# A change to a kernel

A Trainium2 kernel in Tile. Each change is traced through the code before it is run; then its result is given, and at the end why.

## The inputs

From the reference program:

~~~python
D_MODEL = 1024
BATCH = 1
SEQ = 128
DEPTH = 2
DEC_BATCH = 1
DEC_SEQ = 512
PAST_LEN = 128
GRID_W = 64
D_MIX = D_MODEL
M_HEADS = 4
M_DK = 32
M_DV = 64
G_HEADS = 4
G_DK = 32
G_DV = 64
G_RANK = 16
G_TAU = 16.0
A_HEADS = 8
A_DNOPE = 64
A_DROPE = 32
A_DV = 64
A_DQ = 256
A_DC = 128
A_SCALE = (A_DNOPE + A_DROPE) ** -0.5
CHUNK = 64
Q_BLOCK = 128
ROPE_BASE = 10000.0
FFN_HIDDEN = ((8 * D_MODEL + 3 * 256 - 1) // (3 * 256)) * 256
ALPHA = (2 * DEPTH) ** 0.25
BETA = (8 * DEPTH) ** -0.25
IN_SPLITS = (M_HEADS * M_DK, M_HEADS * M_DK, M_HEADS * M_DV, M_HEADS * M_DV, 4 * M_HEADS,
             G_HEADS * G_DK, G_HEADS * G_DK, G_HEADS * G_DV, G_HEADS * G_DV, 2 * G_RANK,
             A_DQ, A_DC, A_DROPE)
IN_COLS = sum(IN_SPLITS)
kernel_name = 'hybrid_mlstm_gla_mla_diffusion_step'
~~~

The reference program's inputs, by name, type and shape:

~~~text
x_prompt: float32 [1, 128, 1024]
x_sample: float32 [1, 512, 1024]
state_mlstm_C: float32 [1, 2, 2, 4, 32, 64]
state_mlstm_n: float32 [1, 2, 2, 4, 32]
state_mlstm_m: float32 [1, 2, 2, 4]
state_gla_S: float32 [1, 2, 2, 4, 32, 64]
cache_mla_ckv: float32 [1, 2, 128, 128]
cache_mla_krope: float32 [1, 2, 128, 32]
c: float32 [1, 1024]
c_ctx: float32 [1024]
w_ada: float32 [2, 1024, 6144]
b_ada: float32 [2, 6144]
w_in: float32 [2, 1024, 2000]
m_gate_b: float32 [2, 16]
m_norm_g: float32 [2, 256]
g_w2: float32 [2, 2, 16, 128]
g_b2: float32 [2, 2, 128]
g_norm_g: float32 [2, 256]
a_q_norm_g: float32 [2, 256]
a_kv_norm_g: float32 [2, 128]
a_w_uq: float32 [2, 256, 768]
a_w_ukv: float32 [2, 128, 1024]
w_out: float32 [2, 1024, 1024]
ln1_g: float32 [2, 1024]
ln1_b: float32 [2, 1024]
w_ffn_gate: float32 [2, 1024, 2816]
w_ffn_up: float32 [2, 1024, 2816]
w_ffn_down: float32 [2, 2816, 1024]
ln2_g: float32 [2, 1024]
ln2_b: float32 [2, 1024]
~~~

## The kernel

This version passes the check below. Parts that the changes do not touch are left out, as marked.

~~~python
import numpy as np
import concourse.bass as bass
import concourse.tile as tile
from concourse import mybir
F32 = mybir.dt.float32
F32R = mybir.dt.float32r
U8 = mybir.dt.uint8
AF = mybir.ActivationFunctionType
ALU = mybir.AluOpType
AX = mybir.AxisListType
PSUM = bass.MemoryType.PSUM
DRAM = bass.MemoryType.DRAM
L = 2
D = 1024
NT = 5
# ... lines 16 to 19 left out
ASC = 96 ** -0.5
CHUNKS = (8, 7, 7)
LEVELS = (64, 32, 16, 8, 4, 2, 1)
NSEG = len(LEVELS) + 2
GN = (256, 384)
GO = (0, 256)
# ... lines 26 to 28 left out
def build(nc, tc, I, O, dbg=None, layers=L, stop=None):
    V, S, P, T = nc.vector, nc.scalar, nc.gpsimd, nc.tensor
    def dma(out, in_):
        return nc.sync.dma_start(out=out, in_=in_)
    def pool(name, bufs=1, **kw):
        return tc.tile_pool(name=name, bufs=bufs, reuse_waits="tile", **kw)
    def act(out, in_, f, **kw):
        return S.activation(out=out, in_=in_, func=f, **kw)
    def tt(out, a, b, op, e=V):
        return e.tensor_tensor(out=out, in0=a, in1=b, op=op)
    def ts(out, a, s1, s2, o0, o1=None, e=V):
        if o1 is None:
            return e.tensor_scalar(out, a, s1, None, op0=o0)
        return e.tensor_scalar(out, a, s1, s2, op0=o0, op1=o1)
    def stt(out, a, s, b, o0, o1, e=V):
        return e.scalar_tensor_tensor(out=out, in0=a, scalar=s, in1=b, op0=o0, op1=o1)
    def mm(out, lhsT, rhs, start=True, stop=True):
        return T.matmul(out, lhsT, rhs, start=start, stop=stop)
    def mm3(out, a, b, start, stop):
        mm(out, a[0], b[0], start, False)
        mm(out, a[0], b[1], False, False)
        mm(out, a[1], b[0], False, stop)
# ... lines 51 to 54 left out
        return S.add_instruction(mybir.InstLoadActFuncSet(name=nc.get_next_instruction_name(), act_func_set_id=k))
    ADD, SUB, MUL, MAX, MIN = ALU.add, ALU.subtract, ALU.mult, ALU.max, ALU.min
# ... lines 57 to 63 left out
    def psum(name, **tags):
        st = ExitStack()
        p = st.enter_context(tc.tile_pool(name=name, bufs=1, space=PSUM, reuse_waits="tile"))
# ... lines 67 to 71 left out
    def pt(t, name):
        p, n, w = ring[t]
        return p.tile([128, 512] if w == 1 else [128, w, 512], F32, tag=t, bufs=n, name=name)
    def pa(name="pa"):
        return pt("a", name)
    def pb(name="pb"):
        return pt("b", name)
    def pq(name="pq"):
        return pt("q", name)
    RAW, SPL, TAIL = 4, 3, 2
    def raw(name="raw"):
        return wp.tile([128, 1024], F32, tag="raw", bufs=RAW, name=name)
    def wsplit(src, n=1024, own=None):
        r = raw()
        dma(r[:, :n] if len(src.shape) == 2 else
            r[:, :n].rearrange("p (a b) -> p a b", a=src.shape[1]), src)
        p, tag, bufs = own or (wp, "w", SPL)
        h = p.tile([128, 1024], F32R, tag=tag + "h", bufs=bufs, name="wh")
        l = p.tile([128, 1024], F32R, tag=tag + "l", bufs=bufs, name="wl")
        act(h[:, :n], r[:, :n], AF.Copy)
        tt(l[:, :n], r[:, :n], h[:, :n].bitcast(F32), SUB)
        return h, l
    ident = cst.tile([128, 128], F32, name="ident")
    dma(ident, I["c_ident"])
    ones = cst.tile([128, 1], F32, name="ones")
# ... lines 97 to 101 left out
    wseg = cst.tile([128, 2, NSEG * 128], F32R, name="wseg")
    def late_constants():
        dma(maskT, I["c_mask"])
        lvf = raw("lvf")[:, :160].rearrange("p (a b) -> p a b", a=5)
# ... lines 106 to 108 left out
        for d in range(2):
            V.tensor_copy(expd[:, d].rearrange("p (h x) -> p h x", h=4),
                          ident[0:64, 32 * d:32 * d + 4].unsqueeze(2).to_broadcast([64, 4, 32]))
        for d in range(2):
            for a in range(0, NSEG * 128, 576):
                r = raw()
                dma(r[:, :576], I["c_wseg"][:, d, a:a + 576])
                V.tensor_copy(wseg[:, d, a:a + 576], r[:, :576])
    cT = cst.tile([128, 8, 2], F32, name="cT")
    dma(cT, I["cT"])
    scT = cst.tile([128, 8, 32], F32, name="scT")
    V.memset(scT, 0.0)
    act(scT[:, :, 0:2], cT, AF.Silu)
    tc.keep_in_program_order(load_set(EXP_LN_SET))
    grow = dram.tile([L, 2, 2, 1024], F32, name="grow")
    xsp = dram.tile([NT, 128, 1024], F32, name="xsp")
# ... lines 125 to 152 stand in the diff
            T.transpose(tr[:, b * 128:(b + 1) * 128], rows[:, b * 128:(b + 1) * 128], ident)
        trv = tr.rearrange("p (b j c) -> p b j c", b=4, j=4)
        parts = {0: ((0, 0), (1, 2)), 1: ((2, 2),), 2: ((3, 0),)}[grp]
        for part, j0 in parts:
            V.tensor_copy(mt[:, part].rearrange("p (j b) c -> p b j c", j=2), trv[:, :, j0:j0 + 2, 0:2])
        if grp:
            j0 = 0 if grp == 1 else 2
            for j in range(2):
                dma(grow[l, grp - 1, :, j * 512:(j + 1) * 512], rows[32 * (j0 + j):32 * (j0 + j) + 2, :])
        yield
    lngb = {}
    def affine(l, which, ln):
        mt = modT[l]
        A = cst.tile([128, 8, 2], F32, tag="affA", bufs=2, name="affA")
        B = cst.tile([128, 8, 2], F32, tag="affB", bufs=2, name="affB")
        sh, sc = mt[:, 2 * which], mt[:, 2 * which + 1]
        ts(A, sc, 1.0, None, ADD)
        if ln is None:
            V.tensor_copy(B, sh)
        else:
            g = cst.tile([128, 2, 8], F32, tag="lnfm", bufs=2, name="lnfm")
            dma(g, I["ln_fm"][ln[0], :, 2 * ln[1]:2 * ln[1] + 2, :])
            gg = g[:, 0].unsqueeze(2).to_broadcast([128, 8, 2])
            bb = g[:, 1].unsqueeze(2).to_broadcast([128, 8, 2])
            tt(B, A, bb, MUL)
            tt(B, B, sh, ADD)
# ... lines 179 to 183 left out
    def to_hT(z, t, AB, hT, tmp_pool):
        g, o = tcol(t)
        c = 0 if t == 0 else 1
        A, B = AB
        for hf in range(2):
            tr = pb("hTt")
# ... lines 190 to 193 left out
            for j in range(4):
                k = hf * 4 + j
                if j % 2:
                    act(tmp[:, j], tr[:, j * 128:(j + 1) * 128], AF.Identity, scale=A[:, k, c:c + 1], bias=B[:, k, c:c + 1])
                else:
                    ts(tmp[:, j], tr[:, j * 128:(j + 1) * 128], A[:, k, c:c + 1], B[:, k, c:c + 1], MUL, ADD)
            h, l = hT[g]
            act(h[:, hf * 4:hf * 4 + 4, o:o + 128], tmp, AF.Copy)
            tt(l[:, hf * 4:hf * 4 + 4, o:o + 128], tmp, h[:, hf * 4:hf * 4 + 4, o:o + 128].bitcast(F32), SUB)
    def rstd_small(out, a, tp, eps, n):
        pr = a.shape[0]
        ae = tp.tile([128, n], F32, tag=f"rs_a{n}", bufs=2, name="rs_a")[:pr]
        y = tp.tile([128, n], F32, tag=f"rs_y{n}", bufs=2, name="rs_y")[:pr]
        t1 = tp.tile([128, n], F32, tag=f"rs_t{n}", bufs=2, name="rs_t")[:pr]
        ts(ae, a, eps, None, ADD)
        act(y, ae, AF.Ln)
        act(y, y, AF.Exp, scale=-0.5)
        tt(t1, y, y, MUL)
        stt(t1, t1, -0.5, ae, MUL, MUL)
        stt(out, t1, 1.5, y, ADD, MUL)
    def hsplit(h, l, src):
        act(h, src, AF.Copy)
        tt(l, src, h.bitcast(F32), SUB)
    def first_units(l):
        return [(I["w_inM"][l], 112), (I["w_inA"][l, 3], 128), (I["w_inA"][l, 4], 128)]
    def mixer(l, hT, adas, pm0, ws=None):
# ... lines 220 to 232 stand in the diff
        gn = pp.tile([128, 512], F32, name="gn")
        dma(gn, I["gn"][l:l + 1, :].to_broadcast([128, 512]))
        b2 = pp.tile([128, 256], F32, name="b2")
        dma(b2, I["g_b2"][l:l + 1, :].to_broadcast([128, 256]))
        gw2 = pp.tile([96, 256], F32, name="gw2")
        dma(gw2[64:96, :], I["g_w2"][l])
        ksc = pp.tile([128, 8], F32, name="ksc")
        def weave(n):
            for _ in range(n):
                next(adas, None)
        def a_tile(src, M, evac, n=1024, wv=0, w=None, gs=(0, 1)):
            weave(wv)
            wh, wl = w or wsplit(src, n)
            wh = wh[:, :n].rearrange("p (k m) -> p k m", k=8)
            wl = wl[:, :n].rearrange("p (k m) -> p k m", k=8)
            for g in gs:
                acc = pa("acc")
                h, lo = hT[g]
                for k in range(8):
                    mm3(acc[:M, :GN[g]], (wh[:, k], wl[:, k]), (h[:, k], lo[:, k]), k == 0, k == 7)
                evac(acc[:M, :GN[g]], slice(GO[g], GO[g] + GN[g]))
        def b_quarter(q, evac, wv=0):
            ws = []
            for u in range(2):
                weave(wv)
                ws.append(wsplit(I["w_inB"][l, q, u]))
# ... lines 259 to 300 left out
        for dst, src, r in ((I_, 96, 0), (F_, 100, 0), (I_, 104, 32), (F_, 108, 32)):
# ... lines 302 to 307 left out
        act(e_, e_, AF.Ln, bias=1.0)
# ... lines 309 to 352 left out
        for i, (src, sc) in enumerate(((I_, -1.0), (e_, KSC), (eg, 1.0))):
            tr = pb("tokT")
# ... lines 355 to 378 left out
        for t in range(NT):
            tr = pb("kT")
# ... lines 381 to 405 left out
        for t in range(NT):
# ... lines 407 to 419 left out
            for p in range(2):
                sq = pq("qk")
# ... lines 422 to 427 left out
            for d in range(2):
# ... lines 429 to 434 left out
                act(hr[:, d], o[:, :260].rearrange("p (h v) -> p h v", h=4), AF.Copy)
            dn = mp.tile([128, 2, 4, 1], F32, tag="dn", bufs=2, name="dn")
            stt(dn, hr[:, :, :, 64:65], -1.0, hr[:, :, :, 64:65], MUL, MAX)
            tt(dn, dn, tok[:, 2, t].unsqueeze(3), MAX)
            V.reciprocal(dn, dn)
            hs = mp.tile([128, 4, 64], F32, tag="hs", bufs=2, name="hs")
            tt(hr[:, :, :, 0:64], hr[:, :, :, 0:64], dn.to_broadcast([128, 2, 4, 64]), MUL)
            tt(hs, hr[:, 0, :, 0:64], hr[:, 1, :, 0:64], ADD)
            mean = mp.tile([128, 4], F32, tag="mean", bufs=2, name="mean")
            V.tensor_reduce(mean, hs, AX.X, ADD)
            ts(mean, mean, -1.0 / 64, None, MUL)
            hc = mouts[t] = pp.tile([128, 4, 64], F32, tag="hc", bufs=NT, name="hc")
            tt(hc, hs, mean.unsqueeze(2).to_broadcast([128, 4, 64]), ADD)
            act(hs, hc, AF.Square)
            V.tensor_reduce(ssq[:, t, 0], hs, AX.X, ADD)
        m1.close()
        b_quarter(1, lambda acc, t: act(gv[:, t, :], acc, AF.Copy), wv=2)
        def evs(dst, sc=1.0):
            return lambda a, c: act(dst[:, c], a, AF.Copy, scale=sc)
        a_tile(I["w_inA"][l, 5], 128, evs(qg, KSC), wv=2)
        a_tile(I["w_inA"][l, 6], 128, evs(kg), wv=2)
        g1 = ExitStack()
        gp = g1.enter_context(pool(f"gla{l}"))
        At, qh, kh = {}, {}, {}
        Stt, Sc = {}, {}
        for d in range(2):
# ... lines 461 to 489 stand in the diff
                    mm(ep[:, :384], lgh[:, d * 128:(d + 1) * 128], w, True, False)
# ... lines 491 to 499 stand in the diff
            V.tensor_copy(totd[:, t, 0:1], E[0][:, 7, 127:128])
            V.tensor_copy(totd[:, t, 1:2], E[1][:, 7, 0:1])
            tr = pb("khT")
# ... lines 503 to 510 stand in the diff
                k_, q_ = kg[:, c], qg[:, c]
                tt(v(Xk[:, i], 0), v(E[0][:, i], 0), v(k_, 0), MUL, e=P)
# ... lines 513 to 519 stand in the diff
                for hh in range(2):
                    h = 2 * p + hh
                    r = slice(32 * h, 32 * h + 32)
                    mm(lv[0:64, hh, 0:64], Xk[r, 0, 0:64], Xq[r, 0, 64:128])
                    mm(lv[64:128, hh, 0:64], Xk[r, 0, 64:128], Xq[r, 0, 0:64])
                    for b in range(4):
                        o = slice(32 * b, 32 * b + 32)
                        ob = slice(32 * (b ^ 1), 32 * (b ^ 1) + 32)
                        mm(lv[o, hh, 64:96], Xk[r, 1, o], Xq[r, 1, ob])
                        for i in range(2, 7):
                            mm(lv[o, hh, 32 + 32 * i:64 + 32 * i], Xk[r, i, o], Xq[r, i, o])
                        oc = slice(t * 128 + 32 * b, t * 128 + 32 * b + 32)
# ... lines 532 to 538 stand in the diff
                                      lv[:, :, 96 + 32 * i:128 + 32 * i])
                for b in range(4):
                    o = slice(32 * b, 32 * b + 32)
# ... lines 542 to 612 stand in the diff
                U = pb("U2")
                for h in range(4):
                    mm(U[32 * h:32 * h + 32, 0:64], kh[t][:, d, 32 * h:32 * h + 32], gv[:, t, 64 * h:64 * h + 64])
                if j == 0:
                    V.tensor_copy(Sout[:, d], U[:, 0:64])
                else:
# ... lines 619 to 636 stand in the diff
            act(sqr, go, AF.Square)
            V.tensor_reduce(ssq[:, t, 1], sqr, AX.X, ADD)
            rs = gp.tile([128, 8], F32, tag="rs8", bufs=2, name="rs8")
            a8 = gp.tile([128, 8], F32, tag="a8", bufs=2, name="a8")
            ts(a8, ssq[:, t].rearrange("p a b -> p (a b)"), 1.0 / 64, None, MUL)
            rstd_small(rs, a8, gp, 1e-6, 8)
            for i, src in enumerate((mouts[t], go)):
                for h in range(4):
                    stt(src[:, h], src[:, h], rs[:, 4 * i + h:4 * i + h + 1], gate[i, t][:, 64 * h:64 * h + 64], MUL, MUL)
# ... lines 646 to 651 stand in the diff
            for k in range(4):
                T.transpose(tr[:, k * 128:(k + 1) * 128], mixs[k // 2, t][:, (k % 2) * 128:(k % 2) * 128 + 128], ident)
            g, of = tcol(t)
            mh, ml = mixT[g]
            act(mh[:, 0:4, of:of + 128], tr.rearrange("p (k x) -> p k x", k=4), AF.Copy)
            tt(ml[:, 0:4, of:of + 128], tr.rearrange("p (k x) -> p k x", k=4),
               mh[:, 0:4, of:of + 128].bitcast(F32), SUB)
        g1.close()
        persist.close()
        pm.close()
# ... lines 662 to 713 stand in the diff
        def proj(p):
            for hh in range(2):
                Qs[2 * p + hh] = [ap.tile([96, 640], F32R, tag=f"Q{j}", bufs=3, name="Qh") for j in range(2)]
            for hh in range(2):
                h = 2 * p + hh
                for j in range(2):
                    dma(Qs[h][j][64:96, :].bitcast(F32), qr[h // 4][j][32 * (h % 4):32 * (h % 4) + 32, :].bitcast(F32))
            for g in range(2):
                acc, c = q_acc(p, g, pa("qacc"))
                for hh in range(2):
                    q = Qs[2 * p + hh]
                    hsplit(q[0][0:64, c], q[1][0:64, c], acc[64 * hh:64 * hh + 64])
            w = slice(p * 128, (p + 1) * 128)
            for cc in range(2):
                acc = pa("kacc")
                c = slice(cc * 384, (cc + 1) * 384)
                mm3(acc[:, :384], (wkv[0][:, w], wkv[1][:, w]), (ckv[0][:, c], ckv[1][:, c]), True, True)
                for hh in range(2):
                    k = Kt[(2 * p + hh) % 3]
                    hsplit(k[0][0:64, c], k[1][0:64, c], acc[64 * hh:64 * hh + 64, :384])
        def scores(h):
            q, k = Qs[h], Kt[h % 3]
            for t in range(1, NT):
                sp = pq("sp")
                for cc in range(2):
# ... lines 739 to 748 stand in the diff
            sp = pb("spp")
            for hh in range(2):
                h = 2 * p + hh
                q, k = Qs[h], Kt[h % 3]
# ... lines 753 to 764 stand in the diff
                T.transpose(tr[:, (t - 1) * 128:t * 128], Ps[h, t][:, kt * 128:(kt + 1) * 128], ident)
            PT = ap.tile([128, 512], F32, tag="PT", bufs=6, name="PT")
            if kt % 2:
                V.tensor_copy(PT, tr)
            else:
                act(PT, tr, AF.Copy)
# ... lines 771 to 800 stand in the diff
            show(f"att{p}", on)
            for g in range(2):
                mh, ml = mixT[g]
                hsplit(mh[:, 4 + p], ml[:, 4 + p], on[:, GO[g]:GO[g] + GN[g]])
        proj(0)
        scores(0)
        for p in range(4):
            scores(2 * p + 1)
            prompt_scores(p)
            PA = [ptile(2 * p, kt) for kt in range(NT)]
            if p < 3:
                proj(p + 1)
                scores(2 * p + 2)
# ... lines 814 to 819 stand in the diff
    def b_form(units, lhs, nk, evac, own=None):
        tl = [pa("accd") for _ in range(NT)]
        tail = len(units) - TAIL - (2 if own else 0)
        held = []
        for ui, (src, ks) in enumerate(units):
            wh, wl = wsplit(src, 512 * len(ks), own if own and tail <= ui < tail + 2 else None)
            if ui >= tail:
                held.append((wh, wl, ks))
                continue
            for i, k in enumerate(ks):
                c = slice(512 * i, 512 * i + 512)
                for t in range(NT):
                    mm3(tl[t], lhs(k, t), (wh[:, c], wl[:, c]), k == 0, False)
        for t in range(NT):
            for wh, wl, ks in held:
                for i, k in enumerate(ks):
                    c = slice(512 * i, 512 * i + 512)
                    mm3(tl[t], lhs(k, t), (wh[:, c], wl[:, c]), k == 0, k == nk - 1)
            evac(tl[t], t)
    def norm_rows(fp, x, t, st):
        mv = fp.tile([128, 2], F32, tag="mv", bufs=2, name="mv")
        V.bn_aggr(mv, st)
        rs = fp.tile([128, 1], F32, tag="lrs", bufs=2, name="lrs")
        rstd_small(rs, mv[:, 1:2], fp, 1e-5, 1)
        nb = fp.tile([128, 1], F32, tag="lnb", bufs=2, name="lnb")
        stt(nb, mv[:, 0:1], -1.0, rs, MUL, MUL)
        act(x, x, AF.Identity, scale=rs, bias=nb)
    def tail_half(l, mixT, xsrc, adas):
        fs = psum(f"ps_f{l}", a=(6, 1), b=(2, 1)) if l or layers == 1 else psum(f"ps_f{l}", a=(5, 1), b=(2, 1), c=(1, 1))
        fp = fs.enter_context(pool(f"ffn{l}"))
        arp[0] = fp
# ... lines 851 to 862 left out
            def f(acc, t):
                c = slice(hf * 512, hf * 512 + 512)
                tmp = fp.tile([128, 512], F32, tag="etmp", bufs=2, name="etmp")
                tt(tmp, acc, gt[:, 0 if t == 0 else 1, c], MUL)
                if first:
                    stt(x[t][:, c], x[t][:, c], ALPHA, tmp, MUL, ADD)
                else:
                    tt(x[t][:, c], x[t][:, c], tmp, ADD)
                if stats is not None:
                    V.bn_stats(stats[t][:, hf], x[t][:, c])
# ... lines 873 to 886 left out
        AB = affine(l, 1, (l, 0))
        hh = hT_tiles()
# ... lines 889 to 896 left out
        for hf in range(2):
# ... lines 898 to 907 left out
        for ci, nm_ in enumerate(CHUNKS):
# ... lines 909 to 949 left out
            if last:
                tc.keep_in_program_order(load_set(EXP_LN_SET))
                if l + 1 < layers:
                    AB = affine(l + 1, 0, (l, 1))
# ... lines 954 to 982 left out
    for t in range(NT):
        r = p0.tile([128, 1024], F32, tag="xrow", bufs=NT, name="xrow")
        dma(r, xin(t))
        for hf in range(2):
            tr = pb("hTt")
# ... lines 988 to 994 left out
    for hf in range(2):
        acc = pq("ada")
        bias = p0.tile([64, 512], F32, tag="adab", bufs=2, name="adab")
# ... lines 998 to 1005 left out
        rows = p0.tile([64, 512], F32, tag="adar", bufs=2, name="adar")
# ... lines 1007 to 1045 left out
def _consts():
# ... lines 1047 to 1072 left out
    c["c_rope"] = np.stack([np.tile(cos, (4, 1)), np.tile(sin, (4, 1))], 1)
    return c
def layout(x):
# ... lines 1076 to 1082 left out
    sp = np.cumsum((128, 128, 256, 256, 16, 128, 128, 256, 256, 32, 256, 128, 32))[:-1]
    mq, mk, mv, mo, mg, gq, gk, gv, gg, ga, acq, ackv, akr = np.split(w, sp, axis=2)
# ... lines 1085 to 1092 left out
    o["w_inB"] = np.stack([a.reshape(L, 2, 4, 128, 256).transpose(0, 1, 3, 2, 4).reshape(L, 2, 128, 1024)
                           for a in (mv, gv, mo, gg)], 1)
    gb = np.zeros((L, 64, 2), f)
# ... lines 1096 to 1099 left out
    o["gn"] = np.concatenate([x["m_norm_g"], x["g_norm_g"]], 1)
    w2 = np.zeros((L, 32, 256), f)
# ... lines 1102 to 1104 left out
    o["g_b2"] = x["g_b2"].reshape(L, 256)
    o["agn"] = np.stack([x["a_q_norm_g"][:, :128], x["a_q_norm_g"][:, 128:], x["a_kv_norm_g"]], 2)
    uq = x["a_w_uq"].reshape(L, 2, 128, 8, 96)
    nope, rope = uq[..., :64].reshape(L, 2, 128, 512), uq[..., 64:]
    o["w_uq"] = np.concatenate([nope, rope.reshape(L, 2, 128, 256), rope[..., sw].reshape(L, 2, 128, 256)], 3)
    ukv = x["a_w_ukv"].reshape(L, 128, 8, 128)
    o["w_ukv"] = np.concatenate([ukv[..., :64].reshape(L, 128, 512), ukv[..., 64:].reshape(L, 128, 512)], 2)
    o["ckvT"] = x["cache_mla_ckv"][0].transpose(0, 2, 1)
    o["krT"] = x["cache_mla_krope"][0].transpose(0, 2, 1)
    o["w_out"] = halves(x["w_out"])
    ln = np.stack([x["ln1_g"], x["ln1_b"], x["ln2_g"], x["ln2_b"]], 1)
    o["ln_rows"] = ln
    o["ln_fm"] = ln.reshape(L, 4, 8, 128).transpose(0, 3, 1, 2)
    for n in ("gate", "up"):
# ... lines 1119 to 1133 stand in the diff
    o["m0"] = m0
    return {k: np.ascontiguousarray(v) for k, v in o.items()}
OUTS = [("yp", (128, D)), ("ys", (512, D)), ("C", (L, 2, 4, 32, 64)), ("n", (L, 2, 4, 32)), ("m", (L, 2, 4)),
        ("S", (L, 2, 4, 32, 64)), ("ckv", (L, 128, 128)), ("kr", (L, 128, 32))]
def make():
    import concourse.bacc as bacc
    return bacc.Bacc("TRN2", target_bir_lowering=False, num_devices=1, dynamic_dma_scratch_size=2048)
def program(nc, arrays, **kw):
    I = {k: nc.dram_tensor(k, v.shape, mybir.dt.from_np(v.dtype), kind="ExternalInput").ap() for k, v in arrays.items()}
    O = {k: nc.dram_tensor("o_" + k, s, F32, kind="ExternalOutput").ap() for k, s in OUTS}
# ... lines 1144 to 1146 left out
def kernel(**inputs):
    from concourse.bass_utils import run_bass_kernel_spmd
# ... lines 1149 to 1153 left out
    g = {k: r["o_" + k] for k, _ in OUTS}
    return (g["yp"].reshape(1, 128, D), g["ys"].reshape(1, 512, D), g["C"][None], g["n"][None], g["m"][None],
            g["S"][None], g["ckv"][None], g["kr"][None])
~~~

## The check

Each version is built for the chip and then run in the instruction-level simulator with its race detector on. The run must end, and the outputs must be finite and agree with the reference within bounds. A version can fail by a data race, a semaphore race, a deadlock, NaN or inf, wrong values, a read of memory that it has not written, or a refusal by the build. The simulator fills memory that was never written with NaN and refuses most reads of bytes that still belong to an earlier tile. Tile gives a tile its slot at its first write; tiles of one tag take their slots in the order in which the code first writes them, while other ready work may be reordered; a deadlock over slots is found when the kernel is built.

## Change 1, to the kernel above

~~~diff
--- before.py
+++ after.py
@@ -125,28 +125,24 @@
     modT = {}
     arp = {}
     def araw(name):
-        return arp[0].tile([128, 1024], F32, tag="araw", bufs=2, name=name)
+        return arp[0].tile([128, 512], F32, tag="araw", bufs=3, name=name)
     def ada(l, grp):
         if l not in modT:
             modT[l] = cst.tile([128, 4, 8, 2], F32, name=f"modT{l}")
         mt = modT[l]
         acc = pt("c", "ada")
         for k in range(8):
-            rs = []
-            for hf in range(2):
-                r = araw("araw") if grp or l or (2 * k + hf) % 3 == 2 else raw()
-                dma(r, I["w_ada"][l, k * 128:(k + 1) * 128, grp * 2048 + hf * 1024: grp * 2048 + (hf + 1) * 1024])
-                rs.append(r)
             for j in range(4):
-                mm(acc[32 * j:32 * j + 32, :], scT[:, k, :], rs[j // 2][:, (j % 2) * 512:(j % 2) * 512 + 512],
-                   k == 0, k == 7)
+                r = araw("araw")
+                dma(r, I["w_ada"][l, k * 128:(k + 1) * 128, grp * 2048 + j * 512: grp * 2048 + (j + 1) * 512])
+                mm(acc[32 * j:32 * j + 32, :], scT[:, k, :], r, k == 0, k == 7)
             if k < 7:
                 yield
-        bias = araw("adab")[:, :512]
+        bias = araw("adab")
         for j in range(4):
             dma(bias[32 * j:32 * j + 32, :],
                 I["b_ada"][l:l + 1, grp * 2048 + j * 512: grp * 2048 + (j + 1) * 512].to_broadcast([32, 512]))
-        rows = araw("adar")[:, :512]
+        rows = araw("adar")
         tt(rows, acc, bias, ADD)
         tr = pt("c", "adaT")
         for b in range(4):
@@ -220,13 +216,14 @@
         pm = pm0 if l == 0 else psum(f"ps_m{l}", q=(1, 2), a=(2, 1), b=(4, 1))
         lat = ExitStack()
         pr = lat.enter_context(pool(f"lat{l}", side="right"))
-        akv = pr.tile([128, 640], F32, name="akv")
         misc = pr.tile([112, 640], F32, name="misc")
         cq = (pr.tile([128, 2, 640], F32R, name="cqh"), pr.tile([128, 2, 640], F32R, name="cql"))
         ckv = (pr.tile([128, 768], F32R, name="ckvh"), pr.tile([128, 768], F32R, name="ckvl"))
         persist = ExitStack()
         pp = persist.enter_context(pool(f"persist{l}"))
         arp[0] = pp
+        acq = [pp.tile([128, 640], F32, name=f"acq{i}") for i in range(2)]
+        akv = pp.tile([128, 640], F32, name="akv")
         qg = pp.tile([128, 640], F32, name="qg")
         kg = pp.tile([128, 640], F32, name="kg")
         gv = pp.tile([128, NT, 256], F32, name="gv")
@@ -461,29 +458,50 @@
             Sc[d] = gp.tile([128, 64], F32, name=f"Sc{d}")
             dma(Sc[d], I["sstack"][l, d])
             for j in range(1, 5):
-                Stt[d, j] = gp.tile([128, 256], F32, name=f"S{d}{j}")
+                Stt[d, j] = gp.tile([128, 128], F32, name=f"S{d}{j}")
                 if j == 1:
                     dma(Stt[d, j], I["sinit"][l, d])
                 else:
                     P.memset(Stt[d, j], 0.0)
         totd = gp.tile([128, NT, 2], F32, name="totd")
+        gate, mixs = {}, {}
+        for t in range(NT):
+            for q in range(2):
+                gate[q, t] = gp.tile([128, 256], F32, name=f"gate{q}{t}")
+        def evg(q):
+            def f(acc, t):
+                e = gate[q, t]
+                act(e, acc, AF.Exp, scale=-1.0)
+                act(e, e, AF.Ln, bias=1.0)
+                act(e, e, AF.Exp, scale=-1.0)
+                if q:
+                    tt(e, acc, e, MUL)
+                tt(e, e, gn[:, q * 256:(q + 1) * 256], MUL, e=P)
+            return f
+        Sout = gp.tile([128, 2, 64], F32, name="Sout")
+        for t in range(NT):
+            qh[t] = gp.tile([128, 2, 128], F32, name=f"qh{t}")
+            kh[t] = gp.tile([128, 2, 128], F32, name=f"kh{t}")
+            At[t] = gp.tile([128, 4, 128], F32, name=f"At{t}")
+        g2 = ExitStack()
+        gi = g2.enter_context(pool(f"glat{l}"))
         for t in (0, 1, 4, 2, 3):
             c = slice(t * 128, (t + 1) * 128)
             z = pb("z")
             mm(z[:, :256], misc[64:96, c], gw2[64:96, :])
-            zb = gp.tile([128, 256], F32, tag="zb", bufs=2, name="zb")
-            ze = gp.tile([128, 256], F32, tag="ze", bufs=1, name="ze")
+            zb = gi.tile([128, 256], F32, tag="zb", bufs=2, name="zb")
+            ze = gi.tile([128, 256], F32, tag="ze", bufs=1, name="ze")
             tt(zb, z[:, :256], b2, ADD)
             stt(ze, zb, -1.0, zb, MUL, MIN)
             act(ze, ze, AF.Exp)
             act(ze, ze, AF.Ln, bias=1.0)
             stt(zb, zb, 0.0, ze, MIN, SUB)
-            lgh = gp.tile([128, 256], F32R, tag="lgh", bufs=1, name="lgh")
-            lgl = gp.tile([128, 256], F32R, tag="lgl", bufs=1, name="lgl")
+            lgh = gi.tile([128, 256], F32R, tag="lgh", bufs=1, name="lgh")
+            lgl = gi.tile([128, 256], F32R, tag="lgl", bufs=1, name="lgl")
             hsplit(lgh, lgl, zb)
             E = []
             for d in range(2):
-                Ed = gp.tile([128, NSEG, 128], F32, tag="E", bufs=3, name=f"E{d}")
+                Ed = gi.tile([128, NSEG, 128], F32, tag="E", bufs=3, name=f"E{d}")
                 for s3 in range(3):
                     ep = pb("ep")
                     w = wseg[:, d, s3 * 384:(s3 + 1) * 384]
@@ -491,9 +509,7 @@
                     mm(ep[:, :384], lgl[:, d * 128:(d + 1) * 128], w, False, True)
                     act(Ed[:, 3 * s3:3 * s3 + 3], ep[:, :384].rearrange("p (a b) -> p a b", a=3), AF.Exp, scale=1.0 / 16)
                 E.append(Ed)
-            qh[t] = gp.tile([128, 2, 128], F32, tag="qh", bufs=NT, name="qh")
-            kh[t] = gp.tile([128, 2, 128], F32, tag="kh", bufs=NT, name="kh")
-            kx = gp.tile([128, 2, 128], F32, tag="kx", bufs=1, name="kx")
+            kx = gi.tile([128, 2, 128], F32, tag="kx", bufs=1, name="kx")
             for d in range(2):
                 tt(kx[:, d], kg[:, c], E[d][:, 8], MUL)
                 tt(qh[t][:, d], qg[:, c], E[d][:, 7], MUL)
@@ -503,8 +519,8 @@
             for d in range(2):
                 T.transpose(tr[:, d * 128:(d + 1) * 128], kx[:, d], ident)
             act(kh[t], tr[:, :256].rearrange("p (d x) -> p d x", d=2), AF.Copy)
-            Xk = gp.tile([128, 7, 128], F32, tag="Xk", bufs=1, name="Xk")
-            Xq = gp.tile([128, 7, 128], F32, tag="Xq", bufs=1, name="Xq")
+            Xk = gi.tile([128, 7, 128], F32, tag="Xk", bufs=1, name="Xk")
+            Xq = gi.tile([128, 7, 128], F32, tag="Xq", bufs=1, name="Xq")
             for i, hw in enumerate(LEVELS):
                 def v(a, half):
                     return a.rearrange("p (n s h) -> p n s h", s=2, h=hw)[:, :, half]
@@ -513,7 +529,7 @@
                 tt(v(Xk[:, i], 1), v(E[1][:, i], 1), v(k_, 1), MUL, e=P)
                 tt(v(Xq[:, i], 1), v(E[0][:, i], 1), v(q_, 1), MUL)
                 tt(v(Xq[:, i], 0), v(E[1][:, i], 0), v(q_, 0), MUL)
-            A = At[t] = gp.tile([128, 4, 128], F32, tag="At", bufs=NT, name="At")
+            A = At[t]
             for p in range(2):
                 lv = pq("lv")
                 hs2 = slice(2 * p, 2 * p + 2)
@@ -532,7 +548,7 @@
                         mm(lv[o, hh, 256:288], kg[r, oc], qg[r, oc])
                 act(A[0:64, hs2, 64:128], lv[0:64, :, 0:64], AF.Copy)
                 act(A[64:128, hs2, 0:64], lv[64:128, :, 0:64], AF.Copy)
-                ac = gp.tile([128, 2, 32], F32, tag="ac", bufs=2, name="ac")
+                ac = gi.tile([128, 2, 32], F32, tag="ac", bufs=2, name="ac")
                 tt(ac, lv[:, :, 256:288], dg2.unsqueeze(1).to_broadcast([128, 2, 32]), MUL)
                 for i in range(5):
                     V.copy_predicated(ac, lvm[:, i].unsqueeze(1).to_broadcast([128, 2, 32]),
@@ -542,71 +558,101 @@
                     ob = slice(32 * (b ^ 1), 32 * (b ^ 1) + 32)
                     act(A[o, hs2, ob], lv[o, :, 64:96], AF.Copy)
                     P.tensor_copy(A[o, hs2, o], ac[o])
-        gate, mixs = {}, {}
-        def evg(q):
-            def f(acc, t):
-                e = gate[q, t] = gp.tile([128, 256], F32, tag="gate", bufs=10, name="gate")
-                act(e, acc, AF.Exp, scale=-1.0)
-                act(e, e, AF.Ln, bias=1.0)
-                act(e, e, AF.Exp, scale=-1.0)
-                if q:
-                    tt(e, acc, e, MUL)
-                tt(e, e, gn[:, q * 256:(q + 1) * 256], MUL, e=P)
-            return f
         b_quarter(2, evg(0), wv=2)
         b_quarter(3, evg(1), wv=2)
-        agn = pr.tile([128, 3], F32, name="agn")
+        agn = pp.tile([128, 3], F32, name="agn")
         dma(agn, I["agn"][l])
-        sq = [pr.tile([128, 640], F32, tag="sq2", bufs=2, name="sq2") for _ in range(2)]
-        def evq(i):
+        ts(agn[:, 0:2], agn[:, 0:2], ASC, None, MUL)
+        srcs = (acq[0], acq[1], akv)
+        def evlat(i):
             def f(a, c):
-                act(cq[0][:, i, c], a, AF.Copy, scale=agn[:, i:i + 1])
-                stt(cq[1][:, i, c], a, agn[:, i:i + 1], cq[0][:, i, c].bitcast(F32), MUL, SUB)
-                act(sq[i][:, c], a, AF.Square)
+                act(srcs[i][:, c], a, AF.Copy)
             return f
-        def evkv(a, c):
-            act(akv[:, c], a, AF.Copy)
-        a_tile(I["w_inA"][l, 2], 128, evkv, wv=2)
-        a_tile(I["w_inA"][l, 0], 128, evq(0), wv=2)
-        a_tile(I["w_inA"][l, 1], 128, evq(1), wv=2)
+        for i in range(3):
+            a_tile(I["w_inA"][l, i], 128, evlat(i), wv=2)
         ssp = pa("ssp")
-        def ssum(i, a):
+        for i in range(3):
+            sq = pp.tile([128, 640], F32, tag="sq2", bufs=1, name="sq2")
+            act(sq, srcs[i], AF.Square)
             for t in range(NT):
-                mm(ssp[:, 5 * i + t:5 * i + t + 1], a[:, t * 128:(t + 1) * 128], ones[:, 0:1])
-        ssum(0, sq[0])
-        ssum(1, sq[1])
-        sqk = pr.tile([128, 640], F32, tag="sq2", bufs=2, name="sq2")
-        act(sqk, akv, AF.Square)
-        ssum(2, sqk)
-        ra_ = pr.tile([128, 10], F32, name="ra_")
+                mm(ssp[:, 5 * i + t:5 * i + t + 1], sq[:, t * 128:(t + 1) * 128], ones[:, 0:1])
+        ra_ = pp.tile([128, 10], F32, name="ra_")
         V.tensor_copy(ra_[:, 0:5], ssp[:, 0:5])
         tt(ra_[:, 0:5], ra_[:, 0:5], ssp[:, 5:10], ADD)
         ts(ra_[:, 0:5], ra_[:, 0:5], 1.0 / 256, None, MUL)
         ts(ra_[:, 5:10], ssp[:, 10:15], 1.0 / 128, None, MUL)
-        rr = pr.tile([128, 10], F32, name="rr")
-        rstd_small(rr, ra_, pr, 1e-6, 10)
-        rq = pr.tile([128, 2, NT], F32, name="rq")
-        ts(rq[:, 0], rr[:, 0:5], ASC, None, MUL)
-        ts(rq[:, 1], rr[:, 0:5], -ASC, None, MUL)
-        for t0, n in ((0, 4), (4, 1)):
-            R_ = pa("Rb")
-            for i in range(n):
-                T.transpose(R_[:, i * 128:(i + 1) * 128],
-                            rr[:, 5 + t0 + i:6 + t0 + i].to_broadcast([128, 128]), ident)
-            c = slice(t0 * 128, (t0 + n) * 128)
-            stt(akv[:, c], akv[:, c], agn[:, 2:3], R_[:, :n * 128], MUL, MUL)
-        nc_ = pr.tile([128, 128], F32, name="nc_")
+        rr = pp.tile([128, 10], F32, name="rr")
+        rstd_small(rr, ra_, pp, 1e-6, 10)
+        for j in range(2):
+            for t0, n in ((0, 4), (4, 1)):
+                R_ = pa("Rb")
+                for i in range(n):
+                    T.transpose(R_[:, i * 128:(i + 1) * 128],
+                                rr[:, 5 * j + t0 + i:5 * j + 1 + t0 + i].to_broadcast([128, 128]), ident)
+                c = slice(t0 * 128, (t0 + n) * 128)
+                for i in ((0, 1), (2,))[j]:
+                    stt(srcs[i][:, c], srcs[i][:, c], agn[:, i:i + 1], R_[:, :n * 128], MUL, MUL)
+        for i in range(2):
+            hsplit(cq[0][:, i], cq[1][:, i], acq[i])
+        nc_ = pp.tile([128, 128], F32, name="nc_")
         dma(nc_, I["ckvT"][l])
         for dst, src in ((slice(0, 128), akv[:, 0:128]), (slice(128, 256), nc_), (slice(256, 768), akv[:, 128:640])):
             hsplit(ckv[0][:, dst], ckv[1][:, dst], src)
         tr = pa("ckT")
         T.transpose(tr[:, 0:128], akv[:, 0:128], ident)
         T.transpose(tr[:, 128:160], misc[0:32, 0:128], ident[0:32, 0:32])
-        cko = pr.tile([128, 160], F32, name="cko")
+        cko = pp.tile([128, 160], F32, name="cko")
         V.tensor_copy(cko, tr[:, 0:160])
         dma(O["ckv"][l], cko[:, 0:128])
         dma(O["kr"][l], cko[:, 128:160])
-        Sout = gp.tile([128, 2, 64], F32, name="Sout")
+        g2.close()
+        lat2 = ExitStack()
+        qp = lat2.enter_context(pool(f"qr{l}", side="right"))
+        qr = [[qp.tile([128, 640], F32R, name=f"qr{r}{i}") for i in range(2)] for r in range(2)]
+        Vt = qp.tile([128, 6, 512], F32, name="Vt")
+        krs = [qp.tile([32, 768], F32R, name=f"krs{j}") for j in range(2)]
+        kc = qp.tile([32, 128], F32, name="kc")
+        dma(kc, I["krT"][l])
+        cs = [pp.tile([128, 640], F32, tag="sq2", bufs=1, name="cs")[:, 0:512], akv[:, 0:512]]
+        for i in range(2):
+            dma(cs[i], I["c_rope"][:, i])
+        kr, krt = misc[0:32, 128:640], misc[32:64, 128:640]
+        tt(kr, kr, cs[0][0:32], MUL)
+        tt(krt, krt, cs[1][32:64], MUL)
+        tt(kr, kr, krt, ADD)
+        for c, src in ((slice(0, 128), misc[0:32, 0:128]), (slice(128, 256), kc), (slice(256, 768), kr)):
+            hsplit(krs[0][:, c], krs[1][:, c], src)
+        wuq = [wsplit(I["w_uq"][l, k]) for k in range(2)]
+        def q_acc(m, g, acc):
+            c = slice(GO[g], GO[g] + GN[g])
+            w = slice(m * 128, (m + 1) * 128)
+            for k in range(2):
+                mm3(acc[:, :GN[g]], (wuq[k][0][:, w], wuq[k][1][:, w]), (cq[0][:, k, c], cq[1][:, k, c]), k == 0, k == 1)
+            return acc[:, :GN[g]], c
+        wkv = wsplit(I["w_ukv"][l])
+        def rope_part(r, m, dst):
+            for g in range(2):
+                ac_, c = q_acc(m, g, pa("racc"))
+                act(dst[:, c], ac_, AF.Copy)
+        def rope(r):
+            a, b = acq
+            rope_part(r, 4 + r, a)
+            yield
+            rope_part(r, 6 + r, b)
+            tt(a[:, 128:640], a[:, 128:640], cs[0], MUL)
+            tt(b[:, 128:640], b[:, 128:640], cs[1], MUL)
+            tt(a[:, 128:640], a[:, 128:640], b[:, 128:640], ADD)
+            hsplit(qr[r][0], qr[r][1], a)
+            yield
+        def vals():
+            for kt in range(6):
+                acc = pa("vacc")
+                c = slice(kt * 128, (kt + 1) * 128)
+                mm3(acc, (ckv[0][:, c], ckv[1][:, c]), (wkv[0][:, 512:1024], wkv[1][:, 512:1024]), True, True)
+                act(Vt[:, kt], acc, AF.Copy)
+                yield
+        from itertools import chain
+        prep = chain(rope(0), vals(), rope(1))
         for j in range(0, 4):
             for d in range(2):
                 t = pos2tile(d, j)
@@ -619,18 +665,21 @@
                     stt(Sc[d], Sc[d], totd[:, t, d:d + 1], U[:, 0:64], MUL, ADD)
                     for h in range(4):
                         r = slice(32 * h, 32 * h + 32)
-                        P.tensor_copy(Stt[d, j + 1][r, 64 * h:64 * h + 64], Sc[d][r])
+                        P.tensor_copy(Stt[d, j + 1][r, 64 * (h % 2):64 * (h % 2) + 64], Sc[d][r])
                 if j == 0:
                     dma(O["S"][l, d].rearrange("h d v -> (h d) v"), Sout[:, d])
         gos = {}
         for t in range(NT):
+            next(prep, None)
+            next(prep, None)
             o = pb("go")
-            if t:
-                for d in range(2):
+            for p in range(2):
+                for d in range(2) if t else ():
                     j = t if d == 0 else 5 - t
-                    mm(o[:, :256], qh[t][:, d], Stt[d, j], d == 0, False)
-            for h in range(4):
-                mm(o[:, 64 * h:64 * h + 64], At[t][:, h], gv[:, t, 64 * h:64 * h + 64], not t, not t or h == 3)
+                    r = slice(64 * p, 64 * p + 64)
+                    mm(o[:, 128 * p:128 * p + 128], qh[t][r, d], Stt[d, j][r], d == 0, False)
+                for h in (2 * p, 2 * p + 1):
+                    mm(o[:, 64 * h:64 * h + 64], At[t][:, h], gv[:, t, 64 * h:64 * h + 64], not t, not t or h % 2 == 1)
             go = gos[t] = gp.tile([128, 4, 64], F32, tag="go", bufs=NT, name="go")
             V.tensor_copy(go, o[:, :256].rearrange("p (h v) -> p h v", h=4))
             sqr = gp.tile([128, 4, 64], F32, tag="sqr", bufs=1, name="sqr")
@@ -646,6 +695,8 @@
                 show(f"mix{i}{t}", src)
                 mixs[i, t] = src.rearrange("p h v -> p (h v)")
         weave(100)
+        for _ in prep:
+            pass
         mixT = hT_tiles()
         for t in range(NT):
             tr = pb("mxT")
@@ -662,52 +713,11 @@
         pm = psum(f"ps_a{l}", q=(2, 2), a=(1, 1), b=(2, 1), o=(1, 1))
         at = ExitStack()
         ap = at.enter_context(pool(f"att{l}"))
-        qr = [[ap.tile([128, 640], F32R, name=f"qr{r}{i}") for i in range(2)] for r in range(2)]
-        Vt = ap.tile([128, 6, 512], F32, name="Vt")
         sums = ap.tile([128, NT, 8], F32, name="sums")
         Kt = [[ap.tile([96, 768], F32R, name=f"K{i}{j}") for j in range(2)] for i in range(3)]
-        rp_ = ExitStack()
-        rp = rp_.enter_context(pool(f"rope{l}"))
-        kr = rp.tile([32, 768], F32, name="kr")
-        krs = [rp.tile([32, 768], F32R, name=f"krs{j}") for j in range(2)]
-        cs = rp.tile([128, 2, 512], F32, name="cs")
-        dma(cs, I["c_rope"])
-        krt = pr.tile([128, 640], F32, tag="sq2", bufs=2, name="krt")[0:32, 0:512]
-        V.tensor_copy(kr[:, 0:128], misc[0:32, 0:128])
-        dma(kr[:, 128:256], I["krT"][l])
-        tt(kr[:, 256:768], misc[0:32, 128:640], cs[0:32, 0], MUL)
-        tt(krt, misc[32:64, 128:640], cs[32:64, 1], MUL)
-        tt(kr[:, 256:768], kr[:, 256:768], krt, ADD)
-        hsplit(krs[0], krs[1], kr)
         for i in range(3):
             for j in range(2):
                 dma(Kt[i][j][64:96, :].bitcast(F32), krs[j].bitcast(F32))
-        wuq = [wsplit(I["w_uq"][l, k]) for k in range(2)]
-        def q_acc(m, g, acc):
-            c = slice(GO[g], GO[g] + GN[g])
-            w = slice(m * 128, (m + 1) * 128)
-            for k in range(2):
-                mm3(acc[:, :GN[g]], (wuq[k][0][:, w], wuq[k][1][:, w]), (cq[0][:, k, c], cq[1][:, k, c]), k == 0, k == 1)
-            return acc[:, :GN[g]], c
-        for r in range(2):
-            a = rp.tile([128, 640], F32, tag="ra", bufs=2, name="qra")
-            b = rp.tile([128, 640], F32, tag="rb", bufs=2, name="qrb")
-            for m, dst in ((4 + r, a), (6 + r, b)):
-                acc = pq("racc")
-                for g in range(2):
-                    ac_, c = q_acc(m, g, acc[:, g])
-                    act(dst[:, c], ac_, AF.Copy)
-            tt(a[:, 128:640], a[:, 128:640], cs[:, 0], MUL)
-            tt(b[:, 128:640], b[:, 128:640], cs[:, 1], MUL)
-            tt(a[:, 128:640], a[:, 128:640], b[:, 128:640], ADD)
-            hsplit(qr[r][0], qr[r][1], a)
-        wkv = wsplit(I["w_ukv"][l])
-        for kt in range(6):
-            acc = pt("bao"[kt % 3], "vacc")
-            c = slice(kt * 128, (kt + 1) * 128)
-            mm3(acc, (ckv[0][:, c], ckv[1][:, c]), (wkv[0][:, 512:1024], wkv[1][:, 512:1024]), True, True)
-            act(Vt[:, kt], acc, AF.Copy)
-        rp_.close()
         am = ExitStack()
         ap = am.enter_context(pool(f"am{l}"))
         Qs, Ps, Pp = {}, {}, {}
@@ -739,10 +749,9 @@
                     tc_, kc = slice(t * 128, (t + 1) * 128), slice(128 + cc * 320, 448 + cc * 320)
                     mm3(sp[:, cc, 0:320], (q[0][:, tc_], q[1][:, tc_]), (k[0][:, kc], k[1][:, kc]), True, True)
                 nm = ap.tile([128, 1], F32, tag="nm", bufs=4, name="nm")
-                V.tensor_reduce(nm, sp[:, :, 0:320], AX.XY, MAX)
-                tt(nm, nm, rq[:, 1, t:t + 1], MUL)
+                V.tensor_reduce(nm, sp[:, :, 0:320], AX.XY, MAX, negate=True)
                 Pt = ap.tile([128, 640], F32, tag="Pt", bufs=10, name="Pt")
-                act(Pt.rearrange("p (a b) -> p a b", a=2), sp[:, :, 0:320], AF.Exp, bias=nm, scale=rq[:, 0, t:t + 1],
+                act(Pt.rearrange("p (a b) -> p a b", a=2), sp[:, :, 0:320], AF.Exp, bias=nm,
                     accum_out=sums[:, t, h:h + 1])
                 Ps[h, t] = Pt
         def prompt_scores(p):
@@ -753,12 +762,11 @@
                 mm3(sp[:, hh * 128:(hh + 1) * 128], (q[0][:, 0:128], q[1][:, 0:128]), (k[0][:, 0:128], k[1][:, 0:128]),
                     True, True)
             nm = ap.tile([128, 2], F32, tag="nm2", bufs=2, name="nm2")
-            V.tensor_reduce(nm, sp[:, 0:256].rearrange("p (a b) -> p a b", a=2), AX.X, MAX)
-            ts(nm, nm, rq[:, 1, 0:1], None, MUL)
+            V.tensor_reduce(nm, sp[:, 0:256].rearrange("p (a b) -> p a b", a=2), AX.X, MAX, negate=True)
             Pp[p] = ap.tile([128, 256], F32, tag="Pp", bufs=1, name="Pp")
             for hh in range(2):
                 act(Pp[p][:, hh * 128:(hh + 1) * 128], sp[:, hh * 128:(hh + 1) * 128], AF.Exp, bias=nm[:, hh:hh + 1],
-                    scale=rq[:, 0, 0:1], accum_out=sums[:, 0, 2 * p + hh:2 * p + hh + 1])
+                    accum_out=sums[:, 0, 2 * p + hh:2 * p + hh + 1])
         def ptile(h, kt):
             tr = pb("PT")
             for t in range(1, NT):
@@ -771,30 +779,41 @@
             return PT
         def values(p, PA):
             O_ = pt("o", "O")
-            for kt in range(NT):
-                PB = ptile(2 * p + 1, kt)
-                for hh in range(2):
-                    h = 2 * p + hh
-                    mm(O_[64 * hh:64 * hh + 64, :], Vt[:, 1 + kt, h * 64:(h + 1) * 64], (PA[kt], PB)[hh], kt == 0, kt == NT - 1)
-            tr = pb("PTp")
-            for hh in range(2):
-                T.transpose(tr[:, hh * 128:(hh + 1) * 128], Pp[p][:, hh * 128:(hh + 1) * 128], ident)
-            PTp = ap.tile([128, 256], F32, tag="PTp", bufs=1, name="PTp")
-            V.tensor_copy(PTp, tr[:, 0:256])
-            Op = pb("Op")
-            for hh in range(2):
-                h = 2 * p + hh
-                mm(Op[64 * hh:64 * hh + 64, 0:128], Vt[:, 0, h * 64:(h + 1) * 64], PTp[:, hh * 128:(hh + 1) * 128])
             rec = ap.tile([128, NT, 2], F32, tag="rec", bufs=2, name="rec")
             V.reciprocal(rec, sums[:, :, 2 * p:2 * p + 2])
             Rs = ap.tile([128, 640], F32, tag="Rs", bufs=1, name="Rs")
-            for t0, n in ((0, 4), (4, 1)):
+            PTp = ap.tile([128, 256], F32, tag="PTp", bufs=1, name="PTp")
+            def prompt_T():
+                tr = pb("PTp")
+                for hh in range(2):
+                    T.transpose(tr[:, hh * 128:(hh + 1) * 128], Pp[p][:, hh * 128:(hh + 1) * 128], ident)
+                V.tensor_copy(PTp, tr[:, 0:256])
+            def prompt_O():
+                Op = pa("Op")
+                for hh in range(2):
+                    h = 2 * p + hh
+                    mm(Op[64 * hh:64 * hh + 64, 0:128], Vt[:, 0, h * 64:(h + 1) * 64], PTp[:, hh * 128:(hh + 1) * 128])
+                return Op
+            def recips(t0, n):
                 Rr = pb("Rr")
                 for i in range(n):
                     for hh in range(2):
                         mm(Rr[64 * hh:64 * hh + 64, i * 128:(i + 1) * 128],
                            rec[:, t0 + i, hh:hh + 1].to_broadcast([128, 64]), ident)
                 act(Rs[:, t0 * 128:(t0 + n) * 128], Rr[:, :n * 128], AF.Copy)
+            for kt in range(NT):
+                PB = ptile(2 * p + 1, kt)
+                for hh in range(2):
+                    h = 2 * p + hh
+                    mm(O_[64 * hh:64 * hh + 64, :], Vt[:, 1 + kt, h * 64:(h + 1) * 64], (PA[kt], PB)[hh], kt == 0, kt == NT - 1)
+                if kt == 0:
+                    prompt_T()
+                elif kt == 1:
+                    recips(0, 4)
+                elif kt == 2:
+                    Op = prompt_O()
+                elif kt == 3:
+                    recips(4, 1)
             on = ap.tile([128, 640], F32, tag="on", bufs=1, name="on")
             tt(on[:, 0:128], Op[:, 0:128], Rs[:, 0:128], MUL)
             tt(on[:, 128:640], O_, Rs[:, 128:640], MUL)
@@ -814,6 +833,7 @@
             values(p, PA)
         am.close()
         at.close()
+        lat2.close()
         lat.close()
         pm.close()
         return mixT
@@ -1119,15 +1139,15 @@
         o["w_" + n] = x["w_ffn_" + n].reshape(L, 8, 128, NM, 128).transpose(0, 3, 2, 1, 4).reshape(L, NM, 128, 1024)
     o["w_down"] = x["w_ffn_down"].reshape(L, NM, 128, 2, 512).transpose(0, 3, 1, 2, 4)
     ci = np.zeros((L, 2, 4, 32, 4, 65), f)
-    si = np.zeros((L, 2, 4, 32, 4, 64), f)
+    si = np.zeros((L, 2, 4, 32, 2, 64), f)
     for h in range(4):
         ci[:, :, h, :, h, :64] = x["state_mlstm_C"][0][:, :, h]
         ci[:, :, h, :, h, 64] = x["state_mlstm_n"][0][:, :, h]
-        si[:, :, h, :, h] = x["state_gla_S"][0][:, :, h]
+        si[:, :, h, :, h % 2] = x["state_gla_S"][0][:, :, h]
     o["cstack"] = np.concatenate([x["state_mlstm_C"][0], x["state_mlstm_n"][0][..., None]], 4).reshape(L, 2, 128, 65)
     o["sstack"] = x["state_gla_S"][0].reshape(L, 2, 128, 64)
     o["cinit"] = ci.reshape(L, 2, 128, 260)
-    o["sinit"] = si.reshape(L, 2, 128, 256)
+    o["sinit"] = si.reshape(L, 2, 128, 128)
     m0 = np.zeros((L, 64, 1), f)
     m0[:, 0:4, 0] = x["state_mlstm_m"][0][:, 0]
     m0[:, 32:36, 0] = x["state_mlstm_m"][0][:, 1]
~~~

### Trace

1. The hunks in order.
 - `araw`: [128,1024] x2 becomes [128,512] x3, with one DMA per `j`.
 - `mixer` head: `akv` moves from `pr` to `pp`; `acq` is new.
 - GLA: `Stt` is 128 wide; gates, `Sout`, `qh`, `kh`, `At` are named tiles in `gp`; scratch moves to `gi` (closed by `g2`).
 - Latents: `evlat` stores raw projections, squares go through one-slot `sq2`, and rows are normalised before `cq`.
 - New right-side pool `qp` holds `qr`, `Vt`, `krs`, `kc`. Rope tables land in `sq2` and `akv`; key rope runs inside `misc`; `rope`/`vals` become generators.
 - Output: `Stt` copies, split `go` matmuls, prep drain.
 - Attention: old rope block removed, scale removed, `negate=True`, `values` reordered, `lat2.close()`.
 - `layout`: `si` is two heads wide.

2. `araw`. For k=0, j=0..3 take slots 0, 1, 2, 0. The fourth DMA waits for the first matmul's release. After 32 tiles come `bias` and `rows`, two live tiles in three slots. `acc[32j:32j+32]` has M=32, so `first_mm` at k=0 clears only its own quadrant, as the Trainium skill's PSUM page states. Columns `grp*2048 + j*512` match the former halves.

3. Does the narrow state match its readers? Head h sits in rows 32h..32h+31, columns 64(h%2). In `go`, p=0 reads rows 0..63, giving heads 0 and 1 in output columns 0..127; p=1 reads rows 64..127, heads 2 and 3, in 128..255. The `si` layout `h % 2` and the copy `64 * (h % 2)` agree, and `sinit` is 128 wide like the tile. Unwritten corners hold the memset or the numpy zeros.

4. Do the two groups in `o` damage each other? For t=1: d=0 starts and d=1 adds on columns 0..127, then heads 0 and 1 add, the latter with stop. Only then does p=1 start and clear the bank's bits. Group 0 has no later addition, so its data stays. Different row tiles into one bank are the PSUM danger, but the K=64 matmuls at rows 0 and at rows 64 have K=128 matmuls between them that use all the rows. At t=0 every head starts and stops alone.

5. Slot waits. `sq2` has one slot: each square waits for the previous five `ssp` matmuls, and the `cs[0]` tile waits for the last. The `w` tags have SPL=3: two `wuq` and one `wkv` fill them. After the last `a_tile` no other `wsplit` occurs before `proj(3)`, and `ada` uses `araw`, so no held weight blocks its own reader.

6. Normalisation. `agn[:, 0:2]` is multiplied by ASC. `rr` columns 0..4 come from the two q halves, 5..9 from kv; transposing the broadcast column gives R_[p, x] = rr[x]. For j=0, i=0 and 1 are scaled; for j=1, i=2. Thus q carries ASC/rms before both nope and rope, and the dropped `scale=rq` and the negated max agree with `exp(s - max)`.

7. `akv` as a table: the DMA into `akv[:, 0:512]` follows in code the `ckv` splits and the `ckT` transpose that read it; Tile orders it behind them. `acq` is overwritten by `rope_part` only after both `cq` splits. `krs` is filled in 0..127, 128..255, 256..767, all 768 columns, before the DMAs into `Kt`.

8. Key rope operands. The old code had
 `tt(krt, misc[32:64, 128:640], cs[32:64, 1], MUL)` with `krt` sliced `[0:32, 0:512]`, so the product moved down to partitions 0..31, and the sum read two operands at partition 0. The new lines are
 `kr, krt = misc[0:32, 128:640], misc[32:64, 128:640]`
 `tt(kr, kr, cs[0][0:32], MUL)`: both inputs start at 0.
 `tt(krt, krt, cs[1][32:64], MUL)`: both start at 32, output at 32.
 `tt(kr, kr, krt, ADD)`: in0 starts at partition 0, in1 at 32, both in SBUF, on VectorE by the default `e=V`.

9. Is that last operand pair legal? The Trainium skill's VectorE page says the compiler back end compares the start partitions of the SBUF inputs of `tensor_tensor` and refuses the instruction with NCC_IBIR297 when they differ. Quadrant 0 against quadrant 1 differs. Tile's waiting for such instructions addresses the hang danger, not this refusal. No line copies `krt` to partition 0 first. Values would be right, since lanes pair by index. The instruction is emitted for l=0 and l=1 on every schedule.

10. Do other new pairs have the same shape? `stt(srcs[i]..., agn, R_)` has one PSUM tensor, all at 0. `tt(a[:,128:640], ..., cs[0])` starts at 0. `hsplit(krs...)` has all operands at 0. `tt(on[:, 0:128], Op, Rs)` has one PSUM input. Only the sum in step 8 stands out.

11. Attention PSUM. `Op = pa("Op")` takes the single `a` bank at kt==2, until `on`; the next `proj` that needs it comes after `values` in the code. `Rr`, `PTp` and `PB` rotate through two `b` banks, each evacuated at once. `PT` holds five PA and one PB in six slots. `Vt`, `qr` and `cq` stay open until `lat2.close()` and `lat.close()`, in stack order.

12. Space, as a difference. `gi` releases 2048+1024+2048+13824+1024+7168+512 = 27648 bytes; `qp` takes 10240+12288+6144+512 = 29184. `pp` gains about 10240 for `acq`, `akv`, `sq2`; `pr` loses 7680; `Stt` loses 4096; `araw` loses 2048. The sum is about -2 KiB against a version that fitted. In attention `krs` and `kc` add 6656 against 7680 and more removed from `pr`.

13. Weighing. Groups, layouts, slots and scaling close. The remaining finding is `tt(kr, kr, krt, ADD)` with SBUF inputs at partitions 0 and 32, met before any run and on every schedule. The uncertainty is whether this build applies the back end's refusal, since Tile itself accepts such a pair with extra waits. The forecast is a refusal by the build. If it is accepted, the riskiest access is the table DMA into `akv`, closed by Tile's ordering behind the `ckv` splits.

Verdict before the run: the build refuses it (chance of passing: 42 in 100).

### Result

The version failed with a data race.

~~~text
PsumBankConflict: PSUM bank conflict (core 0): PE WRITE(go_3684) and the earlier PE WRITE(go_3684) both use PSUM bank 0, partitions 0-31, and nothing orders them: the earlier instruction is PE instruction #1908 and engine PE is only synchronized with PE instructions through #1906. PSUM collision: two Tensor Engine matmuls from different row tiles (stationary operands at SBUF partitions 0 and 64, tiling mode 64x128) write the same PSUM bank quadrant (partitions 0-127 and 0-127) without ordering. The PE array runs different row tiles of one tiling mode concurrently; on trn2 this is NRT error 1004 (PSUM_COLLISION) at 4 or more fp32 columns per matmul and silently wrong sums at 1-2 columns.
Prior Instruction I-3686 :  PE Matmult wait:S[Pool_49]>=191 out=[dt.float32@go_3684_set:[[512, 128], [1, 128]]] in=[dt.float32@S14_1594_set:[[128, 64], [1, 128]], dt.float32@qh1_1611_set+128:[[256, 64], [1, 128]]] start_tensor_calc=False stop_tensor_calc=False tile_size=(64, 128) tile_position=(0, 0) 
Current Instruction I-3689 :  PE Matmult out=[dt.float32@go_3684_set+128:[[512, 128], [1, 128]]] in=[dt.float32@S01_1578_set+8192:[[128, 64], [1, 128]], dt.float32@qh1_1611_set+16384:[[256, 64], [1, 128]]] start_tensor_calc=True stop_tensor_calc=False tile_size=(64, 128) tile_position=(64, 0) 
~~~

## Trying a fix

Both writes belong to `go` at t=1. The earlier, I-3686 (PE #1908), reads `S14` (d=1, j=5-1=4) at partition 0 and writes columns 0..127. The current one, I-3689, reads `S01` from partition 64 (8192 = 64 x 128) and writes from column 128. Both use tiling mode 64x128 and bank 0, and PE is synchronized only through #1906. The change set this off by splitting the 128-row state matmul into `r = slice(64 * p, 64 * p + 64)` within one `o`. The two K=128 `At` matmuls between them supply no synchronization that the checker counts, contrary to step 4. Disjoint columns do not help. Each row tile can be given its own bank. The `q` tile has two, indexed by `hh` in `lv`, where heads in different row tiles are already separated that way; p can index it here and the narrow state stays.

~~~diff
--- before.py
+++ after.py
@@ -673,14 +673,15 @@
             next(prep, None)
             next(prep, None)
-            o = pb("go")
+            o = pq("go")
             for p in range(2):
                 for d in range(2) if t else ():
                     j = t if d == 0 else 5 - t
                     r = slice(64 * p, 64 * p + 64)
-                    mm(o[:, 128 * p:128 * p + 128], qh[t][r, d], Stt[d, j][r], d == 0, False)
+                    mm(o[:, p, 0:128], qh[t][r, d], Stt[d, j][r], d == 0, False)
                 for h in (2 * p, 2 * p + 1):
-                    mm(o[:, 64 * h:64 * h + 64], At[t][:, h], gv[:, t, 64 * h:64 * h + 64], not t, not t or h % 2 == 1)
+                    mm(o[:, p, 64 * (h % 2):64 * (h % 2) + 64], At[t][:, h], gv[:, t, 64 * h:64 * h + 64], not t, not t or h % 2 == 1)
             go = gos[t] = gp.tile([128, 4, 64], F32, tag="go", bufs=NT, name="go")
-            V.tensor_copy(go, o[:, :256].rearrange("p (h v) -> p h v", h=4))
+            for p in range(2):
+                V.tensor_copy(go[:, 2 * p:2 * p + 2], o[:, p, 0:128].rearrange("p (h v) -> p h v", h=2))
             sqr = gp.tile([128, 4, 64], F32, tag="sqr", bufs=1, name="sqr")
             act(sqr, go, AF.Square)
~~~

Rows 0..63 now write only bank p=0 of the tile and rows 64..127 only bank p=1. The next t waits for the copies before it reuses the slot. Space is unchanged: `lv` already needs the two-bank `q` ring, and its uses end before `go`. The head columns map back to the same four heads. The remaining risk is a fault hidden by this one, in the moved rope, the attention reorder or the mixed partitions of `kr` and `krt`, which the build did accept. Chance of passing: 82 in 100.

The patched version passed the check.

The run confirms that one bank for each row tile satisfies the check; the patched version was not run on a chip. It cures the fault and keeps the narrow state. It gives up an overlap: `q=(1, 2)` for l=1 has one slot where `b` has four, so each `go` tile waits for the previous copies. "Rows 0..63 now write only bank p=0" holds for the state products; the `At` products use all 128 rows for both banks.

## Why change 1 failed

The deciding rule is in the Trainium skill's PSUM page: different row tiles must not write one bank at the same time, and software must order them. Tile leaves two TensorE writes in queue order only. Before the change `qh[t][:, d]` and `Stt[d, j]` spanned all 128 partitions, so the loop had no row tiles to keep apart.

The skill reports measured errors for such pairs. Whether the full-array products between them would separate this pair on a chip was not run, so harm there is unclear.

The trace in hindsight. Step 4 went wrong. It raised the row-tile danger, then closed it with "have K=128 matmuls between them that use all the rows". That a full-array product orders the tiles on either side was assumed; the checker counted no such order. Step 13 carried the error on: it counted the groups as closed and named the table DMA into `akv` as the riskiest access left, when it was the pair of `go` writes.

Step 8 reads the operands of `tt(kr, kr, krt, ADD)` correctly, at partitions 0 and 32; steps 9 and 13 took the pair as a refusal by the build. The patched version keeps that line and passes, so this check does not refuse it. The skill says that the compiler back end does, with NCC_IBIR297. Step 12's figures recount correctly to -2048 bytes, though they leave out small tiles and are no peak.

To carry over. When a matmul is split over contraction rows, list every PSUM bank quadrant that two row tiles of one tiling mode write and look for a wait or an explicit drain between them; disjoint columns are no separation, and full-array matmuls in between did not count as ordering for this checker.
